# A change to a kernel

A Trainium2 kernel in raw Bass. Each change is traced through the code before it is run; then its result is given, and at the end why.

## The inputs

From the reference program:

~~~python
D_MODEL = 1024
BATCH = 1
SEQ = 256
DEPTH = 1
D_MIX = D_MODEL
D_CONV = D_MIX // 2
CONV_GROUPS = 8
D_GLA = D_MIX - D_CONV
GLA_HEADS = 4
HEAD_V = D_GLA // GLA_HEADS
HEAD_K = HEAD_V // 2
D_GLA_K = GLA_HEADS * HEAD_K
GATE_RANK = 16
GATE_NORMALIZER = 16.0
CHUNK = 64
D_FF = 2816
CONV_WIDTH = 3
EPS = 1e-6
SPLIT_SIZES = (D_CONV, D_CONV, D_CONV,
               D_GLA_K, D_GLA_K, D_GLA, D_GLA,
               GATE_RANK, GATE_RANK)
D_IN = sum(SPLIT_SIZES)
DEPTH_2 = 2
HEAD_DIM = 64
N_HEADS_TOTAL = D_MODEL // HEAD_DIM
N_HEADS_FOX = N_HEADS_TOTAL // 2
N_HEADS_SB = N_HEADS_TOTAL - N_HEADS_FOX
N_HEADS_SWA = N_HEADS_TOTAL
N_KV_SWA = max(1, N_HEADS_SWA // 8)
WINDOW = 128
Q_BLOCK = 128
ROPE_THETA = 500000.0
ROPE_DIM = HEAD_DIM // 4
D_FF_2 = ((8 * D_MODEL // 3 + 127) // 128) * 128
N_EXPERTS = 8
TOP_K = 2
D_FF_EXPERT = 7 * D_MODEL // 2
D_PLE = 256
LN_EPS = 1e-5
N_EVEN = (DEPTH_2 + 1) // 2
N_ODD = DEPTH_2 // 2
DEEPNORM_ALPHA = (2.0 * DEPTH_2) ** 0.25
def setup_inputs(seed=0):
    out = dict(first_inputs(seed))
    for name, value in second_inputs(seed + 1).items():
        if name != "x":
            out[name + "_2"] = value
    return out
def setup_inputs(seed=0):
    import zlib
    import numpy as np
    out = dict(_drawn_inputs(seed))
    spreads = {}
    factors = {'gate_bias_fwd': 3.655, 'gate_bias_bwd': 3.135, 'c_sinks_2': 7.821, 'router_b_2': 6.476}
    for name, (base, spread) in spreads.items():
        noise = np.random.default_rng([zlib.crc32(name.encode()), seed]).standard_normal(out[name].shape)
        drawn = base * np.exp(spread * noise) if base else spread * noise
        out[name] = jnp.asarray(drawn.astype(out[name].dtype))
    for name, factor in factors.items():
        out[name] = (out[name] * factor).astype(out[name].dtype)
    return out
~~~

## The kernel

This version passes the check below. Parts that the changes do not touch are left out, as marked.

~~~python
from contextlib import ExitStack
import concourse.bass as bass
from concourse import mybir
ALU = mybir.AluOpType
ACT = mybir.ActivationFunctionType
F32 = mybir.dt.float32
F32R = mybir.dt.float32r
I32 = mybir.dt.int32
U32 = mybir.dt.uint32
AX_X = mybir.AxisListType.X
P = 128
SEQ, D = 256, 1024
NT = SEQ // P
KD = D // P
NB = 512
RING = 4
# ... lines 17 to 26 left out
DH = 64
# ... lines 28 to 36 left out
N_EXP, D_EXP, D_PLE = 8, 3584, 256
KE = D_EXP // P
ITEMS = N_EXP + 3
ALPHA = 4.0 ** 0.25
SB_SETS = 3
SCW = 3 * P
NEG = -1.0e30
DECAY = 1.0 / 16.0
N_STREAM = ["w_lr", "w_in", "w_out", "w_up", "w_down", "ab_in", "ab_out", "ffn_up", "ffn_down", "ple0", "qkv", "c_out",
            "moe", "ple1"]
def weight_plan(w):
    def wide(m, k, n0, n):
        step = min(k, CHUNK // n) if n < NB else CHUNK // NB
        return (n0, n, [(k0, min(step, k - k0), m) for k0 in range(0, k, step)])
    def project(m, k, n):
        return [wide(m, k, n0, min(NB, n - n0)) for n0 in range(0, n, NB)]
    def gated(m):
        out = []
        for n0 in range(0, D_FF, NB):
            n = min(NB, D_FF - n0)
            out += [wide(m, KD, n0, n), wide(m, KD, D_FF + n0, n)]
        return out
    def ple(i):
        return [wide(w["ple_proj"][i], D_PLE // P, n0, NB) for n0 in range(0, D, NB)] + \
            [wide(w["ple_gate"][i], KD, n0, NB) for n0 in range(0, D, NB)]
# ... lines 62 to 71 left out
MOE_PAIRS = D_EXP // NB
MOE_DOWN = [4] * 6 + [2, 2]
MOE_UP_CHUNKS = MOE_PAIRS * 4
MOE_CHUNKS = MOE_UP_CHUNKS + 2 * len(MOE_DOWN)
def build(nc, a, out, upto="end"):
# ... lines 77 to 86 left out
    live = set(N_STREAM[:stop])
# ... lines 88 to 94 left out
    N_STATIC = c
    width = {cc + i: n * nk for bl in phase.values() for _, cc, _, n, ps in bl for i, (_, nk, _) in enumerate(ps)}
    LOOPS = {"w_in": (3, 2 * NB), "ab_in": (3, 2 * NB), "w_up": (5, NB), "ffn_up": (5, NB)}
    with ExitStack() as ctx:
# ... lines 99 to 108 left out
        def sb(name, shape, dt=F32):
            t = at(name, shape, dt, free[0])
            free[0] += nbytes(shape)
            return t
        def layout(first, *specs):
            made = []
            for name, shape, dt in specs:
                made.append(at(name, shape, dt, first))
                first += nbytes(shape)
            return made
        sems = {}
        def S(name):
            if name not in sems:
                sems[name] = ctx.enter_context(nc.semaphore(name))
            return sems[name]
# ... lines 124 to 129 left out
        ident = sb("ident", [P, P])
        ones = sb("ones", [P, P])
        tri_incl = sb("tri_incl", [P, P])
        tri_excl = sb("tri_excl", [P, P])
        neg_from = sb("neg_from", [P, P])
        neg_ones = sb("neg_ones", [P, P])
        tri_fwd = sb("tri_fwd", [P, P])
        tri_bwd = sb("tri_bwd", [P, P])
        slot_row = sb("slot_row", [P, P])
        head_gain = sb("head_gain", [P, HEAD_V])
        rb_row = sb("rb_row", [P, N_EXP])
        stat = sb("stat", [P, 16])
        bn = sb("bn", [P, NT, 2, 6])
# ... lines 143 to 148 stand in the diff
        (junk,) = layout(at_xt, ("junk", [P, NT, D], F32))
        (p0, logd, tmp0, cum, e1, e2, e3, qk0, conv_w, gate_w, dec, ss8) = layout(
            at_phase, ("p0", [P, NT, D_IN], F32), ("logd", [P, NT, NB], F32), ("tmp0", [P, NT, NB], F32),
            ("cum", [P, 4, SEQ], F32), ("e1", [P, 4, SEQ], F32), ("e2", [P, 4, SEQ], F32),
            ("e3", [P, 4, SEQ], F32), ("qk0", [P, 4, SEQ], F32), ("conv_w", [P, 3, D_HALF], F32),
            ("gate_w", [2 * RANK + 1, 2 * N_GK], F32), ("dec", [P, 4, 4], F32), ("ss8", [P, 3, 8], F32))
        o_logd = at_phase + nbytes([P, NT, D_IN])
        (kout, st, lrt) = layout(
            o_logd, ("kout", [P, NT, NB], F32),
            ("st", [P, 2, 2, 2 * NT, P], F32),
            ("lrt", [2 * RANK + 1, SEQ], F32))
        (state, q_half) = layout(
            at_xt, ("state", [P, 4, 4, HEAD_V], F32), ("q_half", [P, 2, 4, SEQ], F32))
# ... lines 162 to 164 left out
        (p1, qk1, pt, stick, mask_fox, neg_head, ct, fbias, lf, cq, smx, mask_sb, keep_sb) = layout(
            at_phase, ("p1", [P, NT, AB_IN], F32), ("qk1", [P, 8, SEQ], F32), ("pt", [P, 2, SCW], F32),
# ... lines 167 to 170 left out
        (s_all,) = layout(at_xt, ("s_all", [P, N_AB, SCW], F32))
        (p2, qk2, pt2, mask_swa, kdup, rope, rtmp, smx2, sink, s_more) = layout(
            at_phase, ("p2", [P, NT, SWA_IN], F32), ("qk2", [P, 10, SEQ], F32), ("pt2", [P, 2, SCW], F32),
            ("mask_swa", [P, SCW], F32), ("kdup", [P, NT, N_KV, 2, DH], F32),
            ("rope", [P, 2, NT, ROPE_HALF], F32), ("rtmp", [P, 4, NT, 18 * ROPE_HALF], F32),
            ("smx2", [P, 2, 6, NT, 8], F32), ("sink", [P, N_SWA], F32), ("s_more", [P, N_AB, SCW], F32))
        (pn, ppt_hi, ppt_lo) = layout(
# ... lines 178 to 190 stand in the diff
        def sb_bank(g, u):
            return psum[:, (4, 6, 0)[g % SB_SETS] + u, :]
# ... lines 193 to 199 left out
        N_BEFORE_MOE = chunk0.get("moe", N_STATIC)
        R_ITEM = MOE_CHUNKS // RING
        def item_width(k):
            down = MOE_UP_CHUNKS <= k < MOE_CHUNKS
# ... lines 204 to 236 left out
        def _(sp):
            for t in range(NT):
                sp.dma_start(x[:, t, :], a["x"][0, t * P:(t + 1) * P, :]).then_inc(S(f"x_landed{t}"), 16)
            def load(k, r, src, nk, n):
                sp.wait_ge(S("lo_ready"), k + 1 + RING * r)
                sp.dma_start(w_raw[:, k % RING, 0:nk * n].rearrange("p (k n) -> p k n", n=n), src)\
                  .then_inc(S(f"w_landed{k % RING}"), 16)
            def loads(name, r0=0):
                def body(blocks, r):
                    for _, cc, n0, n, ps in blocks:
                        for i, (k0, nk, m) in enumerate(ps):
                            load(cc + i, r + r0, m[k0 * P:(k0 + nk) * P, sl(ncol(name, n0, r), n)]
                                 .rearrange("(k p) n -> p k n", p=P), nk, n)
                split_loop(sp, name, body)
# ... lines 251 to 264 stand in the diff
                            load(k, r, moe_down[bass.ds(e, 1), k0 * P:(k0 + nk) * P, n0:n0 + NB]
# ... lines 266 to 278 stand in the diff
            for q in range(2):
                sp.wait_ge(S("ple_added"), 3 + q)
                sp.dma_start(out[0, :, q * NB:(q + 1) * NB].rearrange("(t p) n -> p t n", p=P), x[:, :, q * NB:(q + 1) * NB])\
                  .then_inc(S("out_landed"), 16)
            sp.wait_ge(S("out_landed"), 32)
        def kv_place(g, c_):
            order = [[(0, 0), (1, 0), (0, 2), (1, 2), (2, 2), (3, 2)], [(0, 1), (1, 1), (2, 3), (3, 3), (2, 1), (3, 1)]]
            i = order[c_ % 2].index((g, c_))
            return scr[:, 2 * (c_ % 2) + i // 4, (i % 4) * P:(i % 4 + 1) * P]
# ... lines 288 to 291 left out
        def _(pool):
            def one(ins):
                pool.drain()
            def gain_row(i):
# ... lines 296 to 298 left out
                pool.dma_start(gain[:, i % 2, :], a[g][l:l + 1, :].broadcast_to([P, D]))\
                    .then_inc(S(f"gain_landed{i % 2}"), 16)
            def keep(t, pattern, first, per_row, fill=0.0, op=ALU.is_ge):
                one(pool.affine_select(out=t, in_=t, pattern=pattern, compare_op=op, fill=fill, base=first,
# ... lines 303 to 308 stand in the diff
                               base=0, channel_multiplier=1).then_inc(S("ident_ready"), 1)
            pool.dma_start(conv_w[:], a["conv_a"].broadcast_to([P, 3, D_HALF])).then_inc(S("conv_w_landed"), 16)
            pool.dma_start(head_gain[:], a["gla_head_norm"].broadcast_to([P, HEAD_V])).then_inc(S("head_gain_landed"), 16)
            pool.dma_start(rb_row[:], a["router_b_2"].broadcast_to([P, N_EXP])).then_inc(S("rb_landed"), 16)
# ... lines 313 to 316 left out
            pool.iota(slot_row[:], pattern=[[1, P]], base=0, channel_multiplier=0,
                      allow_small_or_imprecise_dtypes=True)
            one(None)
            for src, r, cc in (("gate_up_fwd", 0, 0), ("gate_up_bwd", RANK, N_GK)):
                pool.dma_start(gate_w[r:r + RANK, cc:cc + N_GK], a[src][0]).then_inc(S("gate_w_landed"), 16)
            for src, cc in (("gate_bias_fwd", 0), ("gate_bias_bwd", N_GK)):
                pool.dma_start(gate_w[2 * RANK:2 * RANK + 1, cc:cc + N_GK], a[src]).then_inc(S("gate_w_landed"), 16)
# ... lines 324 to 339 left out
            for dst, src in ((gv[1:P, :, :], gc[0:P - 1, :, :]), (gv[0:1, 1:2, :], gc[P - 1:P, 0:1, :]),
                             (ya[0:P - 1, :, :], gc[1:P, :, :]), (ya[P - 1:P, 0:1, :], gc[0:1, 1:2, :])):
                pool.dma_start(dst, src).then_inc(S("shift_landed"), 16)
# ... lines 343 to 349 left out
            pool.tensor_tensor(ya, ya, p0[:, :, C_GB:C_GB + D_HALF], ALU.mult).then_inc(S("ya_ready"), 1)
            if "w_up" in live:
                pool.wait_ge(S("t_source"), 2 * NT)
                pool.dma_start(cw_rows[:], a["conv_ffn"][0].rearrange("j (k p) -> k j p", p=P)).then_inc(S("cw_landed"), 16)
                pool.dma_start(rw[:], a["router_w_2"][0].rearrange("(k p) e -> p k e", p=P)).then_inc(S("rw_landed"), 16)
# ... lines 355 to 358 left out
            if "ab_in" in live:
# ... lines 360 to 362 left out
                pool.dma_start(fbias[:], a["ab_b_f_2"].broadcast_to([P, N_AB])).then_inc(S("fbias_landed"), 16)
# ... lines 364 to 377 left out
            if "qkv" in live:
# ... lines 379 to 384 left out
                pool.dma_start(sink[:], a["c_sinks_2"].broadcast_to([P, N_SWA])).then_inc(S("sink_landed"), 16)
                one(pool.memset(mask_swa[:], 0.0))
                keep(mask_swa[:, 0:P], [[-1, P]], 0, 1, NEG)
                keep(mask_swa[:, P:SCW], [[-1, SEQ]], P, 1, NEG)
                keep(mask_swa[:, P:SCW], [[1, SEQ]], -1, -1, NEG)
                pool.drain().then_inc(S("swa_mask_ready"), 1)
# ... lines 391 to 396 stand in the diff
            for s in range(2):
                act.sem_inc(S(f"acc_free{s}"), 1)
            def copy(o, i, func=ACT.Copy, **kw):
                return act.activation(o, i, func, **kw)
# ... lines 401 to 411 left out
            def operand(m):
                for j in range(4):
                    act.wait_ge(S("t_ready"), 4 * m + j + 1)
                    copy(xt_hi[:, 4 * (j % 2):4 * (j % 2) + 4, (j // 2) * P:(j // 2 + 1) * P],
                         scr[:, j, :].rearrange("p (k n) -> p k n", n=P)).then_inc(S("xt_hi_ready"), 1)
# ... lines 417 to 452 left out
            copy(lrt[0:2 * RANK, :], scr[0:2 * RANK, 0, 0:SEQ])\
                .then_inc(S("lrt_ready"), 1)
            act.wait_ge(S("gate_pre"), 1)
            log_sigmoid_tail(tmp0[:], scr[:, 2:4, :]).then_inc(S("gate_ln"), 1)
            evacuate("w_in", p0)
            act.wait_ge(S("qk_t"), 1)
# ... lines 459 to 464 stand in the diff
            copy(e3[:], e3[:], ACT.Exp).then_inc(S("gla_exp"), 1)
            act.wait_ge(S("q_in"), 1)
            act.wait_ge(S("q_half_zero"), 1)
            for par in range(2):
                v = lambda t: t.rearrange("p g (c q n) -> p (g c) q n", q=2, n=GLA_CHUNK)[:, :, par, :]
                i = copy(v(q_half[:, par]), v(e1[:]))
            i.then_inc(S("q_half_ready"), 1)
            for t in range(NT):
                act.wait_ge(S("kout_t"), t + 1)
                copy(kout[:, t, :], scr[:, 3 * t, :]).then_inc(S("kout_ready"), 1)
# ... lines 475 to 478 left out
            copy(e2[:], psum[:, 0:4, 0:SEQ], ACT.Square).then_inc(S("o_sq"), 1)
# ... lines 480 to 484 left out
            def up_conv(blocks, r):
                (bg, cg, n0, n, _), (bv, cv, _, _, _) = blocks
                j, nc_ = n0 // NB, n // P
                end = cv + (cv - cg)
# ... lines 489 to 504 left out
                wait_used(act, end)
# ... lines 506 to 526 left out
            if "ab_in" in live:
# ... lines 528 to 531 left out
                for g in range(2):
                    for tile in range(4):
                        act.wait_ge(S("ab_t"), 4 * g + tile + 1)
                        copy(qk1[:, 2 * tile:2 * tile + 2, :], scr[:, tile, :].rearrange("p (f n) -> p f n", n=SEQ),
                             scale=DH ** -0.5 if tile < 2 else 1.0).then_inc(S("qk1_ready"), 1)
# ... lines 537 to 540 left out
                def sb_weights(g):
                    act.wait_ge(S("sb_masked"), g + 1)
                    a_ = stick[:, g % SB_SETS]
                    copy(a_, a_, ACT.Exp).then_inc(S("sb_a"), 1)
# ... lines 545 to 567 left out
            def round_p(i):
                act.wait_ge(S("p_t"), i + 1)
                copy(ppt_hi[:], scr[:, 3, :].rearrange("p (k n) -> p k n", n=SEQ)).then_inc(S("ppt_hi_ready"), 1)
# ... lines 571 to 594 left out
            if "qkv" in live:
                operand(7)
                evacuate("qkv", p2)
                for j in range(3):
                    act.wait_ge(S("swa_t"), j + 1)
                    nb = 4 if j < 2 else 2
                    if j < 2:
                        copy(qk2[:, 4 * j:4 * j + 4, :], scr[:, 2 * (j % 2):2 * (j % 2) + 2, :]
                             .rearrange("p b (f n) -> p (b f) n", n=SEQ), scale=DH ** -0.5)\
                            .then_inc(S("qk2_ready"), 1)
                    else:
                        copy(qk2[:, 8:10, :], scr[:, 0, :].rearrange("p (f n) -> p f n", n=SEQ))\
# ... lines 607 to 611 left out
                pace("c_out")
                root(6)
# ... lines 614 to 626 stand in the diff
                    wait_used(act, c0 + 4 * j + 2, r)
                    if j:
                        act.wait_ge(S("mh_ready"), MOE_PAIRS * i + j)
                    copy(mg[:], psum[:, 2 * (j % 2), :], ACT.Silu).then_inc(S("mg_ready"), 1)
                    rounds(4 * j + 4, 4 * j + 6, r)
                    if j:
                        act.wait_ge(S("mh_t"), MOE_PAIRS * i + j)
                        copy(mh_hi[:, 4 * j - 4:4 * j, :], psum[:, 6 + (j - 1) % 2, :].rearrange("p (k n) -> p k n", n=P))\
                            .then_inc(S("mh_hi_ready"), 1)
                    rounds(4 * j + 6, 4 * j + 8, r)
                j = MOE_PAIRS
                act.wait_ge(S("mh_t"), MOE_PAIRS * i + j)
# ... lines 639 to 666 stand in the diff
                me.chunk += RING
                ple(1, 10, n_items * R_ITEM)
        @block.vector
        def _(dve):
            me = Place()
            dve.sem_inc(S("lo_ready"), RING)
            TT, STT, TS = dve.tensor_tensor, dve.scalar_tensor_tensor, dve.tensor_scalar
            def split_chunk(k, r, n):
                dve.wait_ge(S("hi_ready"), k + 1 + RING * r)
                TT(w_lo[:, k % RING, 0:n], w_raw[:, k % RING, 0:n], w_hi[:, k % RING, 0:n].bitcast(F32), ALU.subtract)\
# ... lines 677 to 698 left out
            def rms_before(n, i):
# ... lines 700 to 705 left out
                dve.sem_inc(S("gain_used"), 1)
            def rms_after(n, i, name, done):
# ... lines 708 to 720 left out
                dve.sem_inc(S("gain_used"), 1)
# ... lines 722 to 728 left out
            def follow_add(name):
                for bb, cc, n0, n, ps in phase[name]:
# ... lines 731 to 733 left out
                    dve.sem_inc(S(f"acc_free{bb % 2}"), 1)
            def layer_norm(n, i, src=x):
# ... lines 736 to 747 left out
                dve.sem_inc(S("gain_used"), 2)
# ... lines 749 to 758 left out
            STT(logd[:], scr[:, 2:4, :], 0.0, tmp0[:], ALU.min, ALU.subtract).then_inc(S("logd_ready"), 1)
# ... lines 760 to 791 left out
            for step in range(3):
                for g in range(4):
                    src, dst = (step, step + 1) if g < 2 else (3 - step, 2 - step)
# ... lines 795 to 800 left out
            dve.sem_inc(S("state_ready"), 1)
            dve.sem_inc(S("e2_free"), 1)
# ... lines 803 to 810 left out
            TS(ss8[:, 0, :], ss8[:, 2, :], 1.0 / HEAD_V, RMS_EPS, ALU.mult, ALU.add).then_inc(S("o_ms"), 1)
# ... lines 812 to 830 left out
            def up_conv(blocks, r):
                (bg, cg, n0, n, _), (bv, cv, _, _, _) = blocks
                j, nc_ = n0 // NB, n // P
                def outer_taps(h, u, bb):
# ... lines 835 to 841 left out
                    dve.sem_inc(S(f"acc_free{bb % 2}"), 1)
                round_to(cv + 2)
                outer_taps(0, ug, bg)
                dve.sem_inc(S("gate_conv"), 1)
# ... lines 846 to 851 left out
            def split_h(q, j, nc_):
                dve.wait_ge(S("ht_hi_ready"), q + 1)
                o = (slice(None), slice(4 * j, 4 * j + nc_))
                TT(ht_lo[o], uv[:, 0:nc_, :], ht_hi[o].bitcast(F32), ALU.subtract).then_inc(S("ht_ready"), 1)
# ... lines 856 to 902 left out
            if "ab_in" in live:
# ... lines 904 to 944 left out
                dve.sem_inc(S("t_source"), NT)
# ... lines 946 to 949 left out
            def up_gated(blocks, r):
# ... lines 951 to 956 left out
                TT(uv[:, 0:nc_, :], ug[:, 0:nc_, :], acc_tall(bv % 2, nc_), ALU.mult).then_inc(S(f"acc_free{bv % 2}"), 1)
# ... lines 958 to 982 left out
            if "ple0" in live:
                ple(0, 6)
                dve.sem_inc(S("ple_x"), 1)
            if "qkv" in live:
                dve.sem_inc(S("t_source"), NT)
# ... lines 988 to 1012 left out
                dve.sem_inc(S("t_source"), NT)
            if "c_out" in live:
                operand(8)
                follow_add("c_out")
                layer_norm(6, 8)
# ... lines 1018 to 1034 stand in the diff
                    splits(4 * j + 4, 4 * j + 6, r)
                    if j:
                        lo_h(i, j - 1)
                    dve.wait_ge(S("mg_ready"), MOE_PAIRS * i + j + 1)
                    wait_used(dve, c0 + 4 * j + 4, r)
                    if j >= 2:
# ... lines 1041 to 1088 stand in the diff
                splits(0, 2, 0)
                TT(logits, scr[:, 0, 0:NT * N_EXP].rearrange("p (t e) -> p t e", e=N_EXP),
                   rb_row[:].unsqueeze(1).broadcast_to([P, NT, N_EXP]), ALU.add)
                dve.drain()
                for t in range(NT):
                    dve.max(top8[:, t, :], logits[:, t, :])
                dve.drain()
                TT(gap.unsqueeze(2), top8[:, :, 1:2], top8[:, :, 0:1], ALU.subtract)
                for t in range(NT):
                    dve.max_index(route_u[:, t, :], top8[:, t, :], logits[:, t, :])
                dve.drain().then_inc(S("top_gap"), 1)
                dve.tensor_copy(idxf, route_u[:])
                dve.drain()
                for k, hot in ((0, hot1), (1, hot2)):
                    TT(hot, eid8.unsqueeze(1).broadcast_to([P, NT, N_EXP]), idxf[:, :, k:k + 1].broadcast_to([P, NT, N_EXP]),
                       ALU.is_equal)
# ... lines 1105 to 1155 stand in the diff
                        item(i)
# ... lines 1157 to 1162 stand in the diff
            if "ple1" in live:
                r = n_items * R_ITEM
                me.chunk += RING
                ple(1, 10, r)
        @block.tensor
        def _(pe):
            pe.sem_inc(S("w_used"), RING)
# ... lines 1170 to 1212 left out
            def turn(o, i):
                return pe.transpose(o, i, ident[:])
# ... lines 1215 to 1438 left out
            if "qkv" in live:
# ... lines 1440 to 1442 left out
                for j in range(3):
                    if j == 2:
                        pe.wait_ge(S("qk2_ready"), 1)
                    for f in range(4 if j < 2 else 2):
                        for t in range(NT):
                            src = p2[:, t, (4 * j + f) * P:(4 * j + f + 1) * P] if j < 2 else \
                                kdup[:, t, f, :, :].rearrange("p u n -> p (u n)")
                            o = (f % 2) * SEQ + t * P
                            i = turn(scr[:, (2 * j if j < 2 else 0) + f // 2, o:o + P], src)
                    i.then_inc(S("swa_t"), 1)
                pe.wait_ge(S("qk2_ready"), 3)
                lane = lambda h: slice(DH * (h % 2), DH * (h % 2 + 1))
                for g in range(2):
                    scores(1 + g, lambda h: qk2[lane(h), 4 * g + h // 2, :], lambda h: qk2[lane(h), 8 + g, :])
                for g in range(2):
                    attend(1 + g, (s_all, s_more)[g], lambda h, t: p2[:, t, SWA_V + g * DH:SWA_V + (g + 1) * DH], pt2)
# ... lines 1459 to 1477 stand in the diff
                def chunk(k, o, hi, lo, k0, nk, first, last):
                    pe.wait_ge(S("lo_ready"), RING + c0 + k + 1 + RING * r)
                    slot = (c0 + k) % RING
                    for kk in range(nk):
                        wh, wl = (w[:, slot, kk * NB:(kk + 1) * NB] for w in (w_hi, w_lo))
                        q = k0 + kk
                        mm(o, hi[:, q, :], wh, start=(q == first), stop=False)
                        mm(o, hi[:, q, :], wl, start=False, stop=False)
# ... lines 1486 to 1493 stand in the diff
                    for k in range(4):
                        m = turn(psum[:, 6 + j % 2, k * P:(k + 1) * P], mh[:, j % 2, k * P:(k + 1) * P])
                    m.then_inc(S("mh_t"), 1)
# ... lines 1497 to 1511 stand in the diff
                        pe.wait_ge(S("mh_split"), MOE_PAIRS * i + k0 // 4 + 1)
# ... lines 1513 to 1531 stand in the diff
                for t in range(NT):
                    for k in range(KD):
                        for q, part in enumerate((xt_hi, xt_lo)):
                            m = mm(scr[:, 0, t * N_EXP:(t + 1) * N_EXP], part[:, k, t * P:(t + 1) * P].bitcast(F32), rw[:, k, :],
                                   start=(k == 0 and q == 0), stop=(k == KD - 1 and q == 1))
                m.then_inc(S("logits"), 1)
                turn_p(1)
                pe.wait_ge(S("chosen"), 1)
                sm = lambda t: route[:, 80 + 8 * t:88 + 8 * t]
                mm(scr[:, 1, 0:8], tri_excl[:], sm(0), start=True, stop=True)
                mm(scr[:, 1, 8:16], ones[:], sm(0), start=True, stop=False)
# ... lines 1543 to 1553 stand in the diff
                    with pe.If(i < n_items):
# ... lines 1555 to 1561 stand in the diff
        "p_2", "ln_mix_g_2", "ln_mix_b_2", "ln_ffn_g_2", "ln_ffn_b_2", "ab_w_in_2", "ab_b_f_2", "ab_w_out_2",
        "c_w_qkv_2", "c_sinks_2", "c_w_out_2", "ffn_w_gate_up_2", "ffn_w_down_2", "router_w_2", "router_b_2",
        "moe_w_gate_up_2", "moe_w_down_2", "ple_w_gate_2", "ple_w_proj_2"]
UPTO = "end"
# ... lines 1566 to 1583 left out
~~~

## The check

Each version is built for the chip and then run in the instruction-level simulator with its race detector on. The run must end, and the outputs must be finite and agree with the reference within bounds. A version can fail by a data race, a semaphore race, a deadlock, NaN or inf, wrong values, a read of memory that it has not written, or a refusal by the build. The simulator fills memory that was never written with NaN and refuses most reads of bytes that still belong to an earlier tile.

## Change 1, to the kernel above

~~~diff
--- before.py
+++ after.py
@@ -143,6 +143,7 @@
         route = sb("route", [P, 256])
         route_u = sb("route_u", [P, NT, 8], U32)
         route_i = sb("route_i", [P, 4], I32)
+        slot_id = sb("slot_id", [P, 2 * NT], I32)
         at_xt = free[0]
         at_phase = at_xt + 2 * nbytes([P, KD, SEQ])
         xt_hi, xt_lo = layout(at_xt, ("xt_hi", [P, KD, SEQ], F32R), ("xt_lo", [P, KD, SEQ], F32R))
@@ -178,13 +179,13 @@
             TOP - 3 * nbytes([P, NT, D_PLE]), ("pn", [P, NT, D_PLE], F32), ("ppt_hi", [P, 2, SEQ], F32R),
             ("ppt_lo", [P, 2, SEQ], F32R))
         (sig, p_out) = layout(at_phase, ("sig", [P, 2, NT, NB], F32), ("p_out", [P, NT, D], F32))
-        (xn_hi, xn_lo, xg_hi, xg_lo, mh_hi, mh_lo, mg, mh, rw) = layout(
-            at_phase, ("xn_hi", [P, NT, D], F32R), ("xn_lo", [P, NT, D], F32R), ("xg_hi", [P, KD, P], F32R),
+        (y_row, xg_hi, xg_lo, mh_hi, mh_lo, mg, mh, rw) = layout(
+            at_phase, ("y_row", [P, NT, 2, D], F32), ("xg_hi", [P, KD, P], F32R),
             ("xg_lo", [P, KD, P], F32R), ("mh_hi", [P, KE, P], F32R), ("mh_lo", [P, KE, P], F32R),
             ("mg", [P, NB], F32), ("mh", [P, 2, NB], F32), ("rw", [P, KD, N_EXP], F32))
-        (ys_hi, ys_lo, sel, selt, gslot) = layout(
-            at_xt, ("ys_hi", [P, D], F32R), ("ys_lo", [P, D], F32R), ("sel", [P, NT, P], F32R),
-            ("selt", [P, SEQ], F32R), ("gslot", [P, 1], F32))
+        (x_row, ys) = layout(at_xt, ("x_row", [P, D], F32), ("ys", [P, D], F32))
+        x_slots = nc.dram_tensor("x_slots", (ITEMS + 1, P, D), F32, kind="Internal").ap()
+        y_slots = nc.dram_tensor("y_slots", (ITEMS, P, D), F32, kind="Internal").ap()
         psum = ctx.enter_context(nc.psum_tensor("psum", [P, 8, NB], F32))
         acc = [[psum[:, 2 * s + t, :] for t in range(NT)] for s in range(2)]
         scr = psum[:, 4:8, :]
@@ -251,14 +252,20 @@
             for name in N_STREAM[:min(stop, N_STREAM.index("moe"))]:
                 loads(name)
             if "moe" in live:
-                def expert(e, r):
-                    k = N_BEFORE_MOE
+                def slot_rows(i):
+                    sp.wait_ge(S("x_scattered"), 16 * 2 * NT)
+                    sp.wait_ge(S("x_turned"), i)
+                    sp.dma_start(x_row[:], x_slots[bass.ds(i, 1)].rearrange("o p n -> (o p) n")).then_inc(S("x_row_landed"), 16)
+                def expert(e, i):
+                    k, r = N_BEFORE_MOE, i * R_ITEM
                     for j in range(MOE_PAIRS):
                         for n0 in (j * NB, D_EXP + j * NB):
                             for k0 in (0, 4):
                                 load(k, r, moe_up[bass.ds(e, 1), k0 * P:(k0 + 4) * P, n0:n0 + NB]
                                      .rearrange("e (k p) n -> p (e k) n", p=P), 4, NB)
                                 k += 1
+                        if j == MOE_PAIRS - 2:
+                            slot_rows(i + 1)
                     for n0 in (0, NB):
                         k0 = 0
                         for nk in MOE_DOWN:
@@ -266,13 +273,13 @@
                                  .rearrange("e (k p) n -> p (e k) n", p=P), nk, NB)
                             k, k0 = k + 1, k0 + nk
                 with sp.Fori(0, N_EXP) as i:
-                    expert(i, i * R_ITEM)
+                    expert(i, i)
                 sp.wait_ge(S("routed"), 1)
                 n_items = sp.value_load(route_i[0:1, 3:4], min_val=N_EXP, max_val=ITEMS)
                 for j in range(ITEMS - N_EXP):
                     with sp.If(n_items > N_EXP + j):
                         e = sp.value_load(route_i[0:1, j:j + 1], min_val=0, max_val=N_EXP - 1)
-                        expert(e, (N_EXP + j) * R_ITEM)
+                        expert(e, N_EXP + j)
                     sp.end_ifs()
                 if "ple1" in live:
                     loads("ple1", n_items * R_ITEM)
@@ -303,6 +310,10 @@
                                        channel_multiplier=per_row))
             gain_row(0)
             gain_row(1)
+            if "moe" in live:
+                one(pool.memset(e1[:], 0.0))
+                for i in range(ITEMS + 1):
+                    pool.dma_start(x_slots[i], e1[:].rearrange("p f n -> p (f n)")).then_inc(S("slots_zeroed"), 16)
             pool.memset(ident[:], 0.0)
             one(None)
             pool.affine_select(out=ident[:], in_=ident[:], pattern=[[-1, P]], compare_op=ALU.not_equal, fill=1.0,
@@ -391,6 +402,21 @@
             if "moe" in live:
                 for i in (10, 11):
                     gain_row(i)
+                row_of = lambda t, k: bass.IndirectOffsetOnAxis(ap=slot_id[:, NT * k + t:NT * k + t + 1], axis=0)
+                rows = lambda m: m.rearrange("i p n -> (i p) n")
+                pool.wait_ge(S("slots_zeroed"), 16 * (ITEMS + 1))
+                pool.wait_ge(S("slot_ids"), 1)
+                for t in range(NT):
+                    for k in range(2):
+                        pool.indirect_dma_start(out=rows(x_slots), out_offset=row_of(t, k), in_=x[:, t, :], in_offset=None)\
+                            .then_inc(S("x_scattered"), 16)
+                pool.wait_ge(S("x_scattered"), 16 * 2 * NT)
+                pool.dma_start(x_row[:], x_slots[0]).then_inc(S("x_row0_landed"), 16)
+                pool.wait_ge(S("y_stored"), 1)
+                for t in range(NT):
+                    for k in range(2):
+                        pool.indirect_dma_start(out=y_row[:, t, k, :], out_offset=None, in_=rows(y_slots), in_offset=row_of(t, k))\
+                            .then_inc(S(f"y_landed{t}"), 16)
         @block.scalar
         def _(act):
             me = Place()
@@ -459,6 +485,7 @@
             copy(qk0[:, 0:2, :], scr[:, 1, :].rearrange("p (f n) -> p f n", n=SEQ), scale=HEAD_K ** -0.5)
             copy(qk0[:, 2:4, :], scr[:, 2, :].rearrange("p (f n) -> p f n", n=SEQ)).then_inc(S("qk0_ready"), 1)
             act.wait_ge(S("cum_ready"), 1)
+            act.wait_ge(S("slots_zeroed"), 16 * (ITEMS + 1))
             copy(e1[:], cum[:], ACT.Exp).then_inc(S("gla_exp"), 1)
             copy(e2[:], cum[:], ACT.Exp, scale=-1.0).then_inc(S("gla_exp"), 1)
             act.wait_ge(S("cum_rest"), 1)
@@ -614,13 +641,9 @@
             def rounds(k0, k1, r):
                 for k in range(k0, k1):
                     round_chunk(N_BEFORE_MOE + k, r, item_width(k))
-            def take_item(n, k, r):
-                act.wait_ge(S("gathered"), 3 * n + 1)
-                copy(xg_hi[:], scr[:, 2:4, :].rearrange("p b (k n) -> p (b k) n", n=P)).then_inc(S("xg_hi_ready"), 1)
-                rounds(k, k + 2, r)
-                act.wait_ge(S("gathered"), 3 * n + 3)
-                copy(selt[:], scr[:, 2, 0:SEQ])
-                copy(gslot[:], scr[:, 2, SEQ:SEQ + 1]).then_inc(S("selt_ready"), 1)
+            def take_item(n):
+                act.wait_ge(S("x_turned"), n + 1)
+                copy(xg_hi[:], psum[:, 2:4, :].rearrange("p b (k n) -> p (b k) n", n=P)).then_inc(S("xg_hi_ready"), 1)
             def item(i):
                 c0, r = N_BEFORE_MOE, i * R_ITEM
                 for j in range(MOE_PAIRS):
@@ -639,28 +662,36 @@
                 copy(mh_hi[:, 4 * j - 4:4 * j, :], psum[:, 6 + (j - 1) % 2, :].rearrange("p (k n) -> p k n", n=P))\
                     .then_inc(S("mh_hi_ready"), 1)
                 k = 4 * j + 4
+                rounds(k, k + 2, r)
+                take_item(i + 1)
+                k += 2
                 for n in range(2):
                     end = MOE_UP_CHUNKS + len(MOE_DOWN) * (n + 1)
                     rounds(k, end + 2, r)
                     k = end + 2
                     wait_used(act, c0 + end, r)
-                    copy(ys_hi[:, n * NB:(n + 1) * NB], psum[:, 4 + n, :], scale=gslot[:, 0:1])\
-                        .then_inc(S("ys_hi_ready"), 1)
-                take_item(i + 1, k, r)
+                    copy(ys[:, n * NB:(n + 1) * NB], psum[:, 4 + n, :]).then_inc(S("ys_ready"), 1)
+                act.wait_ge(S("ys_ready"), 2 * i + 4)
+                act.dma_start(y_slots[bass.ds(i, 1)].rearrange("o p n -> (o p) n"), ys[:]).then_inc(S("ys_landed"), 16)
+                rounds(k, k + 1, r)
+                act.wait_ge(S("ys_landed"), 16 * i + 16)
+                rounds(k + 1, k + 2, r)
             if "moe" in live:
                 operand(9)
-                copy(xn_hi[:], x[:]).then_inc(S("xn_hi_ready"), 1)
+                act.sem_inc(S("ys_ready"), 2)
                 round_p(1)
                 rounds(0, 2, 0)
                 act.wait_ge(S("top_gap"), 1)
-                copy(route[:, 142:144], route[:, 140:142], ACT.Exp).then_inc(S("top_exp"), 1)
+                copy(route[:, 146:148], route[:, 144:146], ACT.Exp).then_inc(S("top_exp"), 1)
                 act.wait_ge(S("counted"), 1)
                 n_items = act.value_load(route_i[0:1, 3:4], min_val=N_EXP, max_val=ITEMS)
-                take_item(0, 2, 0)
+                rounds(2, 4, 0)
+                take_item(0)
                 with act.Fori(0, ITEMS) as i:
                     with act.If(i < n_items):
                         item(i)
                     act.end_ifs()
+                act.sem_inc(S("y_stored"), 1)
                 me.cap = N_STATIC
                 root(7)
             if "ple1" in live:
@@ -1018,17 +1049,10 @@
             def splits(k0, k1, r):
                 for k in range(k0, k1):
                     split_chunk(N_BEFORE_MOE + k, r, item_width(k))
-            def select(n):
-                for t in range(NT):
-                    dve.tensor_copy(cur[:, t:t + 1], slotc[:, bass.ds(n + t * ITEMS, 1)])
-                    dve.tensor_copy(cur[:, 2 + t:3 + t], combc[:, bass.ds(n + t * ITEMS, 1)])
-                dve.drain()
-                for t in range(NT):
-                    TS(sel[:, t, :], slot_row[:], cur[:, t:t + 1], None, ALU.is_equal)
-                dve.drain().then_inc(S("sel_ready"), 1)
             def take_item(n):
-                dve.wait_ge(S("gathered"), 3 * n + 2)
-                dve.tensor_copy(xg_lo[:], psum[:, 2:4, :].rearrange("p b (k n) -> p (b k) n", n=P)).then_inc(S("xg_ready"), 1)
+                dve.wait_ge(S("xg_hi_ready"), n + 1)
+                TT(xg_lo[:], psum[:, 2:4, :].rearrange("p b (k n) -> p (b k) n", n=P), xg_hi[:].bitcast(F32), ALU.subtract)\
+                    .then_inc(S("xg_ready"), 1)
             def item(i):
                 c0, r = N_BEFORE_MOE, i * R_ITEM
                 for j in range(MOE_PAIRS):
@@ -1041,48 +1065,32 @@
                         dve.wait_ge(S("mh_t"), MOE_PAIRS * i + j - 1)
                     TT(mh[:, j % 2, :], mg[:], psum[:, 2 * (j % 2) + 1, :], ALU.mult).then_inc(S("mh_ready"), 1)
                     splits(4 * j + 6, 4 * j + 8, r)
-                    if j == 1:
-                        dve.wait_ge(S("gathered"), 3 * i + 3)
-                        select(i + 1)
                 lo_h(i, MOE_PAIRS - 1)
                 k = 4 * MOE_PAIRS + 4
-                for n in range(2):
-                    end = MOE_UP_CHUNKS + len(MOE_DOWN) * (n + 1)
-                    splits(k, end + 2, r)
-                    k = end + 2
-                    dve.wait_ge(S("ys_hi_ready"), 2 * i + n + 1)
-                    o = slice(n * NB, (n + 1) * NB)
-                    STT(ys_lo[:, o], psum[:, 4 + n, :], gslot[:, 0:1], ys_hi[:, o].bitcast(F32), ALU.mult, ALU.subtract)\
-                        .then_inc(S("ys_ready"), 1)
+                splits(k, k + 2, r)
                 take_item(i + 1)
-                for t in range(NT):
-                    dve.wait_ge(S("scattered"), 2 * i + t + 1)
-                    TT(y[:, t, :], y[:, t, :], psum[:, 4 * t:4 * t + 2, :].rearrange("p b n -> p (b n)"), ALU.add)\
-                        .then_inc(S("y_added"), 1)
-                splits(k, k + 2, r)
+                splits(k + 2, MOE_CHUNKS + 4, r)
                 dve.drain()
             def lo_h(i, j):
                 dve.wait_ge(S("mh_hi_ready"), MOE_PAIRS * i + j + 1)
                 TT(mh_lo[:, 4 * j:4 * j + 4, :], psum[:, 6 + j % 2, :].rearrange("p (k n) -> p k n", n=P),
                    mh_hi[:, 4 * j:4 * j + 4, :].bitcast(F32), ALU.subtract).then_inc(S("mh_split"), 1)
             tok = lambda c, w=N_EXP: route[:, c:c + NT * w].rearrange("p (t e) -> p t e", e=w)
-            logits, top8, hot1, hot2, comb, selm, rank1 = (tok(16 * k) for k in range(7))
-            slotc, combc = route[:, 112:135], route[:, 148:171]
-            gap, gap_e, g1, g2 = (route[:, c:c + 2] for c in (140, 142, 144, 146))
-            row8 = lambda k: route[:, 170 + 8 * k:178 + 8 * k]
-            cnt, over, over_before, pick, tmp8, eid8, one8 = (row8(k) for k in range(7))
-            eidf = route[:, 226:230]
-            cur = route[:, 230:234]
-            idxf = route[:, 234:250].rearrange("p (t e) -> p t e", e=8)
+            logits, top8, hot1, hot2, slot_of, selm, past = (tok(16 * k) for k in range(7))
+            on1, on2, idxf = tok(112), tok(128), tok(234)
+            gap, gap_e, g1, g2 = (route[:, c:c + 2] for c in (144, 146, 148, 150))
+            row8 = lambda k: route[:, 152 + 8 * k:160 + 8 * k]
+            cnt, over, over_upto, pick, tmp8, eid8, one8, first8, past8 = (row8(k) for k in range(9))
+            eidf = route[:, 224:228]
+            slotf = route[:, 228:232].rearrange("p (k t) -> p k t", t=NT)
             if "moe" in live:
                 operand(9)
-                dve.wait_ge(S("xn_hi_ready"), 1)
-                TT(xn_lo[:], x[:], xn_hi[:].bitcast(F32), ALU.subtract)
                 TS(y[:], x[:], ALPHA, None, ALU.mult)
-                dve.memset(slotc[:, NT * ITEMS:], 0.0)
-                dve.sem_inc(S("y_added"), 2)
                 dve.memset(one8, 1.0)
                 dve.tensor_copy(eid8, slot_row[:, 0:N_EXP])
+                dve.drain()
+                TS(first8, eid8, float(P), None, ALU.mult)
+                TS(past8, eid8, -float(P), float((N_EXP - 2) * P), ALU.mult, ALU.add)
                 dve.wait_ge(S("logits"), 1)
                 dve.wait_ge(S("rb_landed"), 16)
                 split_p(1)
@@ -1105,51 +1113,51 @@
                 dve.drain()
                 TT(selm, hot1, hot2, ALU.add)
                 dve.drain().then_inc(S("chosen"), 1)
+                dve.wait_ge(S("ranks"), 1)
+                ranks = scr[:, 1, 0:NT * N_EXP].rearrange("p (t e) -> p t e", e=N_EXP)
+                of_tiles = lambda v: v.unsqueeze(1).broadcast_to([P, NT, N_EXP])
+                TS(over, scr[:, 1, 16:24], float(P), None, ALU.is_gt)
+                TS(past, ranks, float(P), None, ALU.is_ge)
+                TT(slot_of, ranks, of_tiles(first8), ALU.add)
+                dve.drain()
+                dve.tensor_tensor_scan(over_upto, one8, over, 0.0, ALU.mult, ALU.add)
+                dve.reduce_sum(eidf[:, 3:4], over, AX_X)
+                dve.drain()
+                STT(past8, over_upto, float(P), past8, ALU.mult, ALU.add)
+                TS(route_i[:, 3:4], eidf[:, 3:4], float(N_EXP), None, ALU.add).then_inc(S("counted"), 1)
+                dve.drain()
+                TT(past, past, of_tiles(past8), ALU.mult)
+                dve.drain()
+                TT(slot_of, slot_of, past, ALU.add)
+                dve.drain()
+                for k, (on, hot) in enumerate(((on1, hot1), (on2, hot2))):
+                    TT(on, slot_of, hot, ALU.mult)
+                dve.drain()
+                for k, on in enumerate((on1, on2)):
+                    dve.reduce_sum(slotf[:, k, :], on, AX_X)
+                dve.drain()
+                dve.tensor_copy(slot_id[:], route[:, 228:232])
+                dve.drain().then_inc(S("slot_ids"), 1)
+                splits(2, 4, 0)
                 dve.wait_ge(S("top_exp"), 1)
-                dve.wait_ge(S("ranks"), 1)
-                sc, cc_ = (v.rearrange("p (t i) -> p t i", i=ITEMS) for v in (slotc[:, 0:NT * ITEMS], combc[:, 0:NT * ITEMS]))
-                TS(rank1, scr[:, 1, 0:NT * N_EXP].rearrange("p (t e) -> p t e", e=N_EXP), 1.0, None, ALU.add)
-                dve.tensor_copy(cnt, scr[:, 1, 16:24])
                 TS(g2, gap_e, 1.0, None, ALU.add)
-                dve.drain()
-                TT(rank1, rank1, selm, ALU.mult)
-                TS(over, cnt, float(P), None, ALU.is_gt)
+                TT(tmp8, over_upto, over, ALU.subtract)
+                dve.drain()
                 dve.reciprocal(g1, g2)
                 dve.drain()
-                TS(sc[:, :, 0:N_EXP], rank1, -1.0, None, ALU.add)
                 TT(g2, g1, gap_e, ALU.mult)
-                dve.tensor_tensor_scan(over_before, one8, over, 0.0, ALU.mult, ALU.add)
-                dve.reduce_sum(eidf[:, 3:4], over, AX_X)
-                dve.drain()
-                for hot, g in ((hot1, g1), (hot2, g2)):
-                    TT(hot, hot, g.unsqueeze(2).broadcast_to([P, NT, N_EXP]), ALU.mult)
-                dve.drain()
-                TT(comb, hot1, hot2, ALU.add)
-                TT(cc_[:, :, 0:N_EXP], hot1, hot2, ALU.add)
-                dve.drain()
-                select(0)
-                TS(route_i[:, 3:4], eidf[:, 3:4], float(N_EXP), None, ALU.add).then_inc(S("counted"), 1)
-                TT(over_before, over_before, over, ALU.subtract)
-                take_item(0)
-                splits(2, 4, 0)
-                dve.drain()
                 for k in range(ITEMS - N_EXP):
-                    TS(pick, over_before, float(k), None, ALU.is_equal)
+                    TS(pick, tmp8, float(k), None, ALU.is_equal)
                     dve.drain()
                     TT(pick, pick, over, ALU.mult)
                     dve.drain()
-                    TT(tmp8, pick, eid8, ALU.mult)
+                    TT(pick, pick, eid8, ALU.mult)
                     dve.drain()
-                    dve.reduce_sum(eidf[:, k:k + 1], tmp8, AX_X)
-                    for src, dst in ((rank1, sc), (comb, cc_)):
-                        TT(hot1, src, pick.unsqueeze(1).broadcast_to([P, NT, N_EXP]), ALU.mult)
-                        dve.drain()
-                        dve.reduce_sum(dst[:, :, N_EXP + k], hot1, AX_X)
-                        dve.drain()
-                    TS(sc[:, :, N_EXP + k], sc[:, :, N_EXP + k], -1.0 - P, None, ALU.add)
+                    dve.reduce_sum(eidf[:, k:k + 1], pick, AX_X)
                     dve.drain()
                 dve.tensor_copy(route_i[:, 0:3], eidf[:, 0:3])
                 dve.drain().then_inc(S("routed"), 1)
+                take_item(0)
                 n_items = dve.value_load(route_i[0:1, 3:4], min_val=N_EXP, max_val=ITEMS)
                 with dve.Fori(0, ITEMS) as i:
                     with dve.If(i < n_items):
@@ -1157,6 +1165,10 @@
                     dve.end_ifs()
                 me.cap = N_STATIC
                 for t in range(NT):
+                    dve.wait_ge(S(f"y_landed{t}"), 32)
+                    for k, g in enumerate((g1, g2)):
+                        STT(y[:, t, :], y_row[:, t, k, :], g[:, t:t + 1], y[:, t, :], ALU.mult, ALU.add)
+                        dve.drain()
                     for h in range(2):
                         dve.bn_stats(bn[:, t, h, :], y[:, t, h * NB:(h + 1) * NB])
                 layer_norm(7, 10, y)
@@ -1459,19 +1471,10 @@
             if "c_out" in live:
                 operand(8, y)
                 project("c_out", xh, xl)
-            def gather(part, b0):
+            def turn_x(n):
                 for k in range(KD):
-                    for t in range(NT):
-                        m = mm(psum[:, b0 + k // 4, (k % 4) * P:(k % 4 + 1) * P], part[:, t, k * P:(k + 1) * P],
-                               sel[:, t, :], start=(t == 0), stop=(t == NT - 1))
-                m.then_inc(S("gathered"), 1)
-            def turn_sel(n):
-                pe.wait_ge(S("xg_hi_ready"), n + 1)
-                for t in range(NT):
-                    turn(psum[:, 6, t * P:(t + 1) * P], sel[:, t, :].bitcast(F32))
-                for t in range(NT):
-                    m = mm(psum[:, 6, SEQ:SEQ + 1], sel[:, t, :].bitcast(F32), cur_pe[:, t:t + 1], start=(t == 0), stop=(t == NT - 1))
-                m.then_inc(S("gathered"), 1)
+                    m = turn(psum[:, 2 + k // 4, (k % 4) * P:(k % 4 + 1) * P], x_row[:, k * P:(k + 1) * P])
+                m.then_inc(S("x_turned"), 1)
             def item(i):
                 c0, r = N_BEFORE_MOE, i * R_ITEM
                 pe.wait_ge(S("xg_ready"), i + 1)
@@ -1486,8 +1489,6 @@
                         m = mm(o, lo[:, q, :], wh, start=False, stop=(q == last))
                     m.then_inc(S("w_used"), 1)
                 def turn_h(j):
-                    if j == 0:
-                        pe.wait_ge(S("selt_ready"), i + 1)
                     pe.wait_ge(S("mh_ready"), MOE_PAIRS * i + j + 1)
                     if j >= 2:
                         pe.wait_ge(S("mh_split"), MOE_PAIRS * i + j - 1)
@@ -1497,15 +1498,13 @@
                 for j in range(MOE_PAIRS):
                     if j >= 2:
                         pe.wait_ge(S("mh_ready"), MOE_PAIRS * i + j - 1)
-                    elif j == 0:
-                        pe.wait_ge(S("y_added"), 2 * i + 1)
                     for h in range(2):
                         for u in range(2):
                             chunk(4 * j + 2 * h + u, psum[:, 2 * (j % 2) + h, :], xg_hi, xg_lo, 4 * u, 4, 0, KD - 1)
                         if h == 0 and j:
                             turn_h(j - 1)
                 k = MOE_UP_CHUNKS
-                pe.wait_ge(S("y_added"), 2 * i + 2)
+                pe.wait_ge(S("ys_ready"), 2 * i + 2)
                 for n in range(2):
                     k0 = 0
                     for nk in MOE_DOWN:
@@ -1513,19 +1512,9 @@
                         chunk(k, psum[:, 4 + n, :], mh_hi, mh_lo, k0, nk, 0, KE - 1)
                         if k == MOE_UP_CHUNKS:
                             turn_h(MOE_PAIRS - 1)
+                            pe.wait_ge(S("x_row_landed"), 16 * i + 16)
+                            turn_x(i + 1)
                         k, k0 = k + 1, k0 + nk
-                pe.wait_ge(S("sel_ready"), i + 2)
-                gather(xn_hi, 6)
-                gather(xn_lo, 2)
-                pe.wait_ge(S("ys_ready"), 2 * i + 2)
-                for t in range(NT):
-                    for n in range(2):
-                        for q, part in enumerate((ys_hi, ys_lo)):
-                            m = mm(psum[:, 4 * t + n, :], selt[:, t * P:(t + 1) * P], part[:, n * NB:(n + 1) * NB],
-                                   start=(q == 0), stop=(q == 1))
-                    m.then_inc(S("scattered"), 1)
-                turn_sel(i + 1)
-            cur_pe = route[:, 232:234]
             if "moe" in live:
                 operand(9, x)
                 pe.wait_ge(S("rw_landed"), 16)
@@ -1543,11 +1532,9 @@
                 mm(scr[:, 1, 8:16], tri_excl[:], sm(1), start=False, stop=True)
                 mm(scr[:, 1, 16:24], ones[:], sm(0), start=True, stop=False)
                 mm(scr[:, 1, 16:24], ones[:], sm(1), start=False, stop=True).then_inc(S("ranks"), 1)
-                pe.wait_ge(S("sel_ready"), 1)
                 pe.wait_ge(S("ppt_ready"), 2)
-                gather(xn_hi, 6)
-                gather(xn_lo, 2)
-                turn_sel(0)
+                pe.wait_ge(S("x_row0_landed"), 16)
+                turn_x(0)
                 pe.wait_ge(S("counted"), 1)
                 n_items = pe.value_load(route_i[0:1, 3:4], min_val=N_EXP, max_val=ITEMS)
                 with pe.Fori(0, ITEMS) as i:
@@ -1555,7 +1542,7 @@
                         item(i)
                     pe.end_ifs()
             if "ple1" in live:
-                pe.wait_ge(S("y_added"), 2 * n_items + 2)
+                pe.wait_ge(S("xg_ready"), n_items + 1)
                 ple(1, 10, n_items * R_ITEM)
 _INS = ["x", "norm_mix_pre", "norm_mix_post", "norm_ffn_pre", "norm_ffn_post", "w_in", "conv_a", "gate_up_fwd",
         "gate_bias_fwd", "gate_up_bwd", "gate_bias_bwd", "gla_head_norm", "w_out", "w_up", "conv_ffn", "w_down",
~~~

### Trace

1. Hunks in order.
   - 143: adds `slot_id` (16 bytes per partition); the bases after it move.
   - 178: `y_row` [P, 2, 2, 1024] replaces `xn_hi` and `xn_lo`. `x_row` and `ys` go at `at_xt`. DRAM `x_slots` (12 items) and `y_slots` (11) appear.
   - 251, 266: SP gains `slot_rows`, with `x_scattered`, `x_turned` and `x_row_landed`.
   - 303: Pool zeroes `e1` and issues 12 DMAs into `x_slots`, counted by `slots_zeroed`.
   - 391: Pool scatters `x`, loads `x_row`, gathers `y_row`.
   - 459: ACT waits for `slots_zeroed` before the Exp into `e1`.
   - 614, 639: ACT `take_item` reads banks 2 and 3, writes `ys` and stores it.
   - 1018 to 1105: DVE drops `select`, computes slot numbers, and keeps the gates for the end.
   - 1157: DVE combines `y_row` into `y`.
   - 1459 to 1555: PE drops gather and scatter matmuls and adds `turn_x`.

2. Sizes of the DRAM zeroing. `e1` is [P, 4, 256], which is 1024 floats per partition, and one `x_slots` item is P by 1024. The shapes agree, and 12 DMAs give 192 = `16 * (ITEMS + 1)`. The memset goes through `one(...)`, which drains before the DMAs issue. Each DMA reads 4096 bytes per partition, and the twelve together move 6 MiB, so the reads stretch over many microseconds after issue.

3. Who else owns the bytes of `e1` while those reads are in flight? From `o_logd` the first layout places `logd` (2*512*4 = 4096), `tmp0` (4096), `cum` (4*256*4 = 4096), so `e1` starts at `o_logd + 12288`. The second layout starts at the same `o_logd`: `kout` takes 4096 and `st` [P,2,2,4,128] takes 2*2*4*128*4 = 8192. `lrt` therefore starts at `o_logd + 12288` too: it is [33, 256], 1024 bytes on partitions 0 to 32, exactly the head of `e1`.

4. When is `lrt` written? ACT runs `copy(lrt[0:2 * RANK, :], scr[0:2 * RANK, 0, 0:SEQ])`, which signals `lrt_ready`. The new `act.wait_ge(S("slots_zeroed"), 16 * (ITEMS + 1))` comes later in ACT's program, after `gate_ln`, `evacuate("w_in", p0)` and the `qk0` copies. It guards the Exp into `e1`, not the write to `lrt`.

5. Could another chain order the zeroing before the `lrt` copy? `slots_zeroed` is a new name, waited on only by that ACT line and by Pool near its end. `ident_ready` is raised by Pool after the twelve DMAs are issued and after the drain in `one(None)`. The gain rows' DMAs were issued before the zeroing. The Trainium skill, "DMA: Bandwidth & Descriptors", states that completion is not FIFO per issuing engine and that only the full semaphore count means that all data landed. So `conv_w_landed` or `gate_w_landed` would not order it either. The lines 417 to 452 are left out, but they are unchanged and cannot name the new semaphore. The read of `e1` by the zeroing DMAs and the write of `lrt` by ACT are not ordered by ACT's own wait for `slots_zeroed`.

6. Consequence in values: if a write of `lrt` lands while a late item is being read, the written partitions of that slot item hold finite values instead of zeros. Filled slots are overwritten by the scatter, and unfilled ones are never gathered. Outputs could well stay right; the conflict itself is what the race detector sees.

7. Slot numbers. For expert e with rank under 128, the slot is 128e + rank. Past 128, `past8` is -128e + 768 + 128*over_upto; with over_upto = 1 the sum is 896 + rank, and rank 128 gives 1024, row 0 of item 8. That is right. With three overflow experts the last slot stays under 1408, inside both tensors. The int32 copy is drained before `slot_ids`.

8. Route columns: `on1` 112..127, `on2` 128..143, gates 144..151, nine rows 152..223, `eidf` 224..227, `slotf` 228..231, `idxf` 234..249. None overlap. ACT reads 144:146 and writes 146:148, matching `gap` and `gap_e`. `g1` and `g2` survive to the combine.

9. `x_row` protocol. Item 0 is loaded by Pool into `x_row` after `x_scattered` reaches 64. `slot_ids` follows `logits`, so PE has finished reading `xt_hi` for the router. SP's `slot_rows(1)` waits `x_turned >= 1`, and PE at item 0 waits `x_row_landed >= 16`. At item 4, SP waits for 5 turns and PE for 80. At item 10, `slot_rows(11)` reads `x_slots[11]`, the twelfth item, which exists and was zeroed. One such DMA is in flight at a time, so its count is not ambiguous. SP places it before pair 6's loads, so PE can reach it without a cycle.

10. Banks. `turn_x(i + 1)` writes banks 2 and 3 after `turn_h(6)`, which waited `mh_ready >= 7i + 7`; ACT's read of pair 5's bank 2 and DVE's read of its bank 3 are earlier. ACT copies `xg_hi` after `x_turned`, DVE subtracts after `xg_hi_ready`, and the next item's matmuls wait `xg_ready`. These two readers are sequential, so no bank conflict arises. Overwriting `xg_hi` is safe because PE issued the turn after its up-projection matmuls, which complete in order.

11. `ys`. ACT seeds `ys_ready` with 2. PE at item 0 waits 2, at item 10 waits 22. ACT waits 4 before the first store, which means both of its copies completed, and `ys_landed >= 16i + 16` closes before the next item overwrites `ys`. `y_stored` follows the loop, so each store has landed before Pool gathers. `y_row` covers the 16384 bytes of the two dropped tiles, and `y_landed{t}` reaches 32 for two gathers.

12. Weighing. Slot arithmetic, item pipeline and banks close. The fault left is step 3's: `lrt` aliases the first 1024 bytes of `e1` while the zeroing DMAs may still read them. It stands on every schedule as a missing order and arises in the first phase, before any MoE work. The forecast is a data race in SBUF between the zeroing DMAs' read and ACT's write of `lrt`.

Verdict before the run: it fails with a data race (chance of passing: 9 in 100).

### Result

The version failed with a data race.

~~~text
RaceCondition: Single-core race (core 0)
WRITE(lrt_89) without proper synchronization with prior op READ(e1_79) that updates None to 16, but this WRITE only waited on None >= 0. The prior op is SDMA packets on SWDGE queue 0 (qPoolDynamic) engines 0,1,2,3,4,5,6,7,8,9,10,11,12,13,14,15 (#2 on engine 0).
Prior Instruction I-1673 :  PL DMACopy out=[dt.float32@x_slots_set:[[1024, 128], [1, 1024]]] in=[dt.float32@e1_79_set:[[1024, 128], [1, 1024]]] queue=qPoolDynamic mode=Copy oob_is_err=True cce_op=AluOpType.bypass single_packet=False ant_dge_precooked=False  update:S[slots_zeroed]+=16
Current Instruction I-3143 : DVE Memset out=[dt.float32@lrt_89_set+8192:[[256, 1], [1, 256]]] mode=Const constant=1065353216  update:S[lrt_ones]++1
~~~

## Trying a fix

Step 3 found the fault: `READ(e1_79)` is I-1673's zeroing read, its full count 16, and `WRITE(lrt_89)` shares those bytes. The writer caught is another one, DVE's constant Memset I-3143 at `+8192`, row 32. The zero source needs bytes outside `lrt`; `e2` supplies them.

~~~diff
--- before.py
+++ after.py
@@ -312,7 +312,7 @@
             gain_row(1)
             if "moe" in live:
-                one(pool.memset(e1[:], 0.0))
+                one(pool.memset(e2[:], 0.0))
                 for i in range(ITEMS + 1):
-                    pool.dma_start(x_slots[i], e1[:].rearrange("p f n -> p (f n)")).then_inc(S("slots_zeroed"), 16)
+                    pool.dma_start(x_slots[i], e2[:].rearrange("p f n -> p (f n)")).then_inc(S("slots_zeroed"), 16)
             pool.memset(ident[:], 0.0)
             one(None)
~~~

`e2` has the shape of `e1` and starts 4096 bytes later, beyond the 1024 bytes of `lrt`. Both `lrt` writers are then clear of the zeroing, and ACT's existing wait for 192 precedes its Exp into `e2`. No count or space total changes. The risk is an early use of `e2` on a left-out line, or a later fault in the MoE part that this race hid; both look unlikely. Chance of passing: 77 in 100.

The patched version passed the check.

The pass confirms that `e2` is a safe zero source in this check; the patched version was not run on a chip. It cures the fault and keeps the early zeroing. One order is now more than needed: the `slots_zeroed` wait still stands before the Exp into `e1`, and could move to just before the Exp into `e2`. That no left-out line uses `e2` early was a guess in the forecast.

## Why change 1 failed

The Trainium skill's page "DMA: Bandwidth & Descriptors" gives the deciding rule: a DMA's own full completion count is what shows that it has finished. Before the change no printed DMA read `e1`, and the first printed use of `e1` was ACT's Exp, behind `cum_ready`; the early writes of `lrt` therefore had no such read to wait for.

On a chip the order is equally missing, but by the code this pair spoils no result: the DMA only reads `lrt`'s bytes. A disturbed zero row gets finite values, is rewritten by the scatter if used, and is never gathered otherwise. Not run. Whether the Pool memset of `e1` itself is ordered with the ones row is not printed.

The trace in hindsight. The forecast was right about the data race and the shared bytes, but not about the writer. Step 3 decided it. Step 12 is off in "ACT's write of `lrt`" for the pair that was caught: the message names DVE's Memset of partition 32. Steps 4 and 6 leave out that second writer: with the memset, partition 32 is exposed and could hold 1.0 in its first 256 columns. Step 5 leaned on left-out lines, and that `slots_zeroed` is new does not exclude a chain through other semaphores there. Its remark that `conv_w_landed` or `gate_w_landed` would not order the pair is false as a general rule. Within one queue of one engine a later packet's write comes after an earlier packet's read, and the zeroing only reads `e1`. All 16 engines add to the count of a DMA that Pool issues, so a wait for the full count of such a later load could order the pair. The message shows that the memset had no wait that the detector counts. The slot arithmetic and item pipeline recount correctly, and the patched version keeps them.

To carry over. When an early DMA borrows a phase buffer as its source, list every tile laid over those bytes under another name, including small constant rows written by another engine, and order every such write after the DMA's reads, most plainly by a wait for its full count, or borrow bytes that no early tile shares.
